# A change to a kernel

A Trainium2 kernel in raw Bass. Each change is traced through the code before it is run; then its result is given, and at the end why.

## The inputs

From the reference program:

~~~python
D_MODEL = 1024
BATCH = 1
SEQ = 256
DEPTH = 1
GRID_W = 64
CTX_LEN = 256
MIX_W = D_MODEL
POOL_W = MIX_W // 2
SSM_W = MIX_W - POOL_W
POOL_WINDOWS = (2, 4, 8, 16)
POOL_GROUPS = len(POOL_WINDOWS)
POOL_GW = POOL_W // POOL_GROUPS
SSM_GROUP = 16
SSM_GROUPS = SSM_W // SSM_GROUP
SSM_STATE = 64
N_EXPERTS = 32
N_EXPERT_GROUPS = 4
EXPERTS_PER_GROUP = N_EXPERTS // N_EXPERT_GROUPS
TOP_K = 2
D_EXPERT = D_MODEL // 2
ROUTE_BLOCK = 128
EPS = 1e-6
DT_MIN = 0.001
DT_MAX = 0.1
N_MOD = 6
kernel_name = "hybrid_pool_s5_moe_prefix_dit"
_drawn_inputs = setup_inputs
def setup_inputs(seed: int = 0) -> dict:
    key = jax.random.key(seed)
    ks = jax.random.split(key, 32)
    nrm = lambda k, shape, s: jax.random.normal(k, shape, jnp.float32) * s
    D = D_MODEL
    G, P, I = SSM_GROUPS, SSM_STATE, SSM_GROUP
    a_im_init = jnp.broadcast_to(math.pi * jnp.arange(P, dtype=jnp.float32), (DEPTH, 2, G, P))
    return {
        "x": nrm(ks[0], (BATCH, SEQ, D), 1.0),
        "c": nrm(ks[1], (BATCH, D), 1.0),
        "ctx": nrm(ks[2], (BATCH, CTX_LEN, D), 1.0),
        "c_ctx": nrm(ks[3], (D,), 1.0),
        "w_mod": nrm(ks[4], (DEPTH, D, N_MOD * D), 0.5 * D ** -0.5),
        "b_mod": nrm(ks[5], (DEPTH, N_MOD * D), 0.02),
        "g_mix": 1.0 + nrm(ks[6], (DEPTH, D), 0.02),
        "g_ffn": 1.0 + nrm(ks[7], (DEPTH, D), 0.02),
        "w_in": nrm(ks[8], (DEPTH, D, MIX_W), D ** -0.5),
        "w_out": nrm(ks[9], (DEPTH, MIX_W, D), MIX_W ** -0.5),
        "w_pool": nrm(ks[10], (DEPTH, POOL_GROUPS, POOL_GW, POOL_GW), POOL_GW ** -0.5),
        "s_pool": 1.0 + nrm(ks[11], (DEPTH, POOL_W), 0.02),
        "ssm_a_re": -0.5 + nrm(ks[12], (DEPTH, 2, G, P), 0.01),
        "ssm_a_im": a_im_init + nrm(ks[13], (DEPTH, 2, G, P), 0.01),
        "ssm_log_dt": jax.random.uniform(ks[14], (DEPTH, 2, G), jnp.float32, math.log(DT_MIN), math.log(DT_MAX)),
        "ssm_b_re": nrm(ks[15], (DEPTH, 2, G, P, I), (2 * I) ** -0.5),
        "ssm_b_im": nrm(ks[16], (DEPTH, 2, G, P, I), (2 * I) ** -0.5),
        "ssm_c_re": nrm(ks[17], (DEPTH, 2, G, I, P), (2 * P) ** -0.5),
        "ssm_c_im": nrm(ks[18], (DEPTH, 2, G, I, P), (2 * P) ** -0.5),
        "ssm_d": nrm(ks[19], (DEPTH, SSM_W), 1.0),
        "w_glu": nrm(ks[20], (DEPTH, SSM_W, SSM_W), SSM_W ** -0.5),
        "b_glu": nrm(ks[21], (DEPTH, SSM_W), 0.02),
        "w_router": nrm(ks[22], (D, N_EXPERTS), D ** -0.5),
        "b_router": nrm(ks[23], (N_EXPERTS,), 0.01),
        "w_gate": nrm(ks[24], (DEPTH, N_EXPERTS, D, D_EXPERT), D ** -0.5),
        "w_up": nrm(ks[25], (DEPTH, N_EXPERTS, D, D_EXPERT), D ** -0.5),
        "w_down": nrm(ks[26], (DEPTH, N_EXPERTS, D_EXPERT, D), D_EXPERT ** -0.5),
        "g_final": 1.0 + nrm(ks[27], (D,), 0.02),
    }
def setup_inputs(seed=0):
    import zlib
    import numpy as np
    out = dict(_drawn_inputs(seed))
    spreads = {}
    factors = {'ctx': 47.864,
     'c_ctx': 29.344,
     'g_mix': 3.061,
     's_pool': 3.651,
     'ssm_a_re': 62.56,
     'ssm_a_im': 19.977,
     'ssm_log_dt': 27.597,
     'ssm_b_re': 24.272,
     'ssm_b_im': 29.68,
     'ssm_c_re': 58.885,
     'ssm_c_im': 23.416,
     'b_glu': 46.817,
     'g_final': 9.646,
     'g_ffn': 4.044}
    for name, (base, spread) in spreads.items():
        noise = np.random.default_rng([zlib.crc32(name.encode()), seed]).standard_normal(out[name].shape)
        drawn = base * np.exp(spread * noise) if base else spread * noise
        out[name] = __import__('jax').numpy.asarray(drawn.astype(out[name].dtype))
    for name, factor in factors.items():
        out[name] = (out[name] * factor).astype(out[name].dtype)
    return out
~~~

## The kernel

This version passes the check below. Parts that the changes do not touch are left out, as marked.

~~~python
import itertools
from contextlib import ExitStack
import numpy as np
import concourse.bass as bass
from concourse import mybir
ALU = mybir.AluOpType
ACT = mybir.ActivationFunctionType
AX = mybir.AxisListType
F32 = mybir.dt.float32
I32 = mybir.dt.int32
P = 128
GRID = 64
WINDOWS = (2, 4, 8, 16)
L = 8
SG = 16
# ... lines 16 to 24 left out
C_ID, C_UP, C_ONE, C_IOTA, C_STACK, C_COLS = 0, 128, 256, 384, 512, 544
V_C, V_CC, V_GM, V_GF, V_SP, V_D, V_BG, V_B2, V_A = 0, 8, 16, 24, 32, 36, 40, 44, 52
V_COLS = V_A + 3 * 32
# ... lines 28 to 35 left out
def pooling_matrices():
    t = np.arange(P)
    m = np.zeros((P, len(WINDOWS), P), np.float32)
    for g, w in enumerate(WINDOWS):
        row, at = t // GRID, t % GRID
# ... lines 41 to 44 left out
def hybrid_block(nc, x, ctx, w_mod, columns, ssm_bc, b_mod_rows, w_in, w_out, w_pool, w_glu, w_router, b_router,
                 w_gate, w_up, w_down, g_final, consts, pool_consts, out):
    D = x.shape[2]
    KD = D // P
    T = x.shape[1]
    NT = T // P
    NE = w_router.shape[1]
    NGRP = 4
    EPG = NE // NGRP
    F = w_gate.shape[3]
# ... lines 55 to 57 left out
    GP = 16
    with ExitStack() as stack:
# ... lines 60 to 62 left out
        def S(name):
            if name not in sems:
                sems[name] = stack.enter_context(nc.semaphore(name))
            return sems[name]
        wts = sb("wts", 2 * 12288)
        ra = sb("ra", 8192)
        rc = sb("rc", 8192)
        cb = sb("cb", 4096)
        ut = sb("ut", 2048)
# ... lines 72 to 74 left out
        vt = sb("vt", V_COLS)
# ... lines 76 to 81 left out
        pairs = sb("pairs", 2, I32)
        ms, rstd, mhalf = small[:, 0:4], small[:, 4:8], small[:, 8:9]
        ms2, rstd2 = small[:, 12:16], small[:, 16:20]
        ps = stack.enter_context(nc.psum_tensor("ps", [P, 8, 512], F32))
        ident = cst[:, C_ID:C_ID + P]
        upper = cst[:, C_UP:C_UP + P]
        ones = cst[:, C_ONE:C_ONE + P]
# ... lines 89 to 94 left out
        WBs = wts[:, 12288:16384].rearrange("p (k n) -> p k n", k=KD)
# ... lines 96 to 99 left out
        tC, tD = ra[:, 3072:3328], ra[:, 3328:3584]
        wpool = lam[:, 0:512].rearrange("p (g n) -> p g n", g=4)
        wo_pool = wts[:, 8192:12288].rearrange("p (k n) -> p k n", k=4)
        wo_ssm = wts[:, 12288:16384].rearrange("p (k n) -> p k n", k=4)
        wglu = wts[:, 16384:18432].rearrange("p (k n) -> p k n", k=4)
        cat = wts[:, 18432:20480].rearrange("p (k t) -> p k t", k=KD)
        xc = ra[:, 0:4096].rearrange("p (t d) -> p t d", t=4)
        hT = ra[:, 4096:8192].rearrange("p (k t) -> p k t", k=KD)
        U8 = ra[:, 0:2048].rearrange("p (g q h c) -> p g q h c", g=8, q=4, h=2)
        SS = wts[:, 20480:24576]
        HP = ra[:, 2048:4096].rearrange("p (r g c) -> p r g c", r=2, g=DG)
# ... lines 111 to 113 left out
        CT = cb[:, 1024:2048].rearrange("p (d r g j) -> p d r g j", d=2, r=2, g=GP)
        BC = cb[:, 0:2048]
        pmat = cb[:, 512:1024].rearrange("p (g t) -> p g t", g=4)
# ... lines 117 to 123 stand in the diff
        LP = lam[:, :].rearrange("p (k r g) -> p k r g", k=9, r=2)
        PW = ps[:, 7, :].rearrange("p (d r g s) -> p d r g s", d=2, r=2, g=GP)
        LPv = LP.rearrange("p k r (d g) -> p d r g k", d=2)
        silc = sil[:, :].rearrange("p (k m) -> p k m", k=KD)
        MC = mcol[:, :].rearrange("p (v k q) -> p v k q", v=6, k=KD)
        wrt = wr[:, 0:KD * NE].rearrange("p (k e) -> p k e", k=KD)
        acc = cb[:, 0:2048]
        ysb = rc[:, 0:1024]
        ysum = rc[:, 1024:2048].rearrange("p (q t c) -> p q t c", q=4, t=L)
        G = rc[:, 2048:3072].rearrange("p (q t c) -> p q t c", q=4, t=L)
        sg = rc[:, 3072:4096].rearrange("p (q t c) -> p q t c", q=4, t=L)
        g1b = ra[:, 6144:7168]
        sh2b = ra[:, 7168:8192]
        gffb = ra[:, 4096:5120]
        g2b = ra[:, 6144:7168]
        gfb = r2[:, 0:1024]
        A2b = rc[:, 0:1024]
# ... lines 141 to 161 left out
        CBv = cb[:, 2048:4096].rearrange("p (d r g m) -> p d r g m", d=2, r=2, g=GP)
# ... lines 163 to 183 left out
        cpart = aux[:, 64:96]
# ... lines 185 to 193 left out
        u_dram = nc.dram_tensor("u_scratch", [P, 2048], F32).ap()
        row_dram = nc.dram_tensor("row_scratch", [2, 2048], F32).ap()
        block = stack.enter_context(nc.Block())
        def gu_load(eng, b, e, half, which="gate up"):
            at = slice(4 * F * half, 4 * F * half + 4 * F)
            for name, dst, src in (("gate", Wg, w_gate), ("up", Wu, w_up)):
                if name in which:
                    eng.dma_start(dst[b].rearrange("p k f -> p (k f)")[:, at],
                                  src[0, e].rearrange("(p k) f -> p (k f)", k=KD)[:, at]).then_inc(S(f"gu_in{b}{half}"), 16)
        def down_load(eng, four, half, which=range(4)):
            at = slice(2 * D * half, 2 * D * half + 2 * D)
            for j in which:
                eng.dma_start(Wd[j].rearrange("p k d -> p (k d)")[:, at],
                              w_down[0, four(j)].rearrange("(p k) d -> p (k d)", k=FC)[:, at]).then_inc(S(f"down_in{half}"), 16)
        def down_load_one(eng, four, f):
            for j in range(4):
                eng.dma_start(Wd[j][:, f, :], w_down[0, four(j)].rearrange("(p k) d -> p k d", k=FC)[:, f, :]).then_inc(S(f"down_one{f}"), 16)
# ... lines 211 to 214 left out
        def _(sp):
            sp.dma_start(vt[:, :], columns).then_inc(S("vec_in"), 16)
            sp.dma_start(modrow[0:97:32], b_mod_rows.rearrange("j (r n) -> j r n", r=3)).then_inc(S("bmod_in"), 16)
# ... lines 218 to 221 left out
            sp.dma_start(BC, ssm_bc).then_inc(S("bc_in"), 16)
            for k in range(KD):
                if k == KD - 1:
# ... lines 225 to 231 stand in the diff
                if r == 1:
                    sp.wait_ge(S("mod_used"), {8: 3, 9: 8, 10: 2}.get(n, n - 2))
                sp.dma_start(wm[n % 3], w_mod[0, k * P:(k + 1) * P, 2048 * r:2048 * (r + 1)]).then_inc(S(f"wmod_in{n % 3}"), 16)
            def last_third(j, gate):
                cols = slice(2048 * 2 + D * gate, 2048 * 2 + D * gate + D)
                sp.dma_start(wm2[j].rearrange("p (a n) -> p a n", a=2),
                             w_mod[0, 2 * j * P:2 * (j + 1) * P, cols].rearrange("(a p) n -> p a n", a=2)).then_inc(S(f"wblock_in{j}"), 16)
            for k in range(3):
# ... lines 240 to 258 stand in the diff
            sp.dma_start(wo_pool, w_out_v[:, 0:4, :]).then_inc(S("wo_pool_in"), 16)
# ... lines 260 to 263 left out
            sp.wait_ge(S("u_pool_mm"), NT)
            sp.dma_start(wglu, w_glu[0].rearrange("(k p) n -> p k n", p=P)).then_inc(S("wglu_in"), 16)
            sp.wait_ge(S("gff_row"), 16)
            sp.dma_start(gffb, row_dram[1:2, 0:D].broadcast_to([P, D])).then_inc(S("gff_in"), 16)
# ... lines 268 to 270 left out
            sp.dma_start(ra[:, 6144:8192], row_dram[0:1].broadcast_to([P, 2048])).then_inc(S("g1_in"), 16)
# ... lines 272 to 278 left out
            for j in range(4):
                sp.wait_ge(S("mod2_used"), 2 * j + 2)
# ... lines 281 to 285 left out
            down_load(sp, lambda j: j, 0, (3,))
# ... lines 287 to 293 stand in the diff
            gu_load(sp, 1, 1, 0)
# ... lines 295 to 301 left out
            def second_two(i):
                for b in range(2):
                    for half in range(2):
                        sp.wait_ge(S("gu_half"), 8 * i + 2 * b + half + 1)
                        gu_load(sp, b, (4 * i + 2 + b) % NE, half)
            def downs(i, half):
                sp.wait_ge(S("down_mm" if half else "down_half"), 4 * i if half else i)
                down_load(sp, lambda j: (4 * i + j) % NE, half)
# ... lines 310 to 316 left out
            sp.wait_ge(S("passes_ready"), 1)
            last_four = sp.value_load(pairs[0:1, 0:1], min_val=NE // 4 - 1, max_val=NE - 1)
# ... lines 319 to 323 left out
            downs(last_four, 0)
            second_two(last_four)
            sp.wait_ge(S("down_mm"), 4 * last_four)
            for f in (2, 3):
                down_load_one(sp, lambda j: (4 * last_four + j) % NE, f)
# ... lines 329 to 333 left out
        def _(gp):
            gp.memset(cb[:, 2048:4096], 0.0).then_inc(S("cb_zero"), 1)
            gp.wait_ge(S("mhalf_set"), 1)
            for t in range(4):
                gp.wait_ge(S("ss_ready"), t + 1)
# ... lines 339 to 353 stand in the diff
                ins.then_inc(S("pw_step"), 1)
# ... lines 355 to 358 left out
            t = ut[:, 0:1024].rearrange("p (g s j) -> p g s j", g=8, s=L)
            for rr, h in ((0, 1), (1, 0), (1, 1)):
                g = slice(8 * h, 8 * h + 8)
                pr = LPv[:, 1, 0, g, 0:L].unsqueeze(3).broadcast_to([P, 8, L, SG])
                pi = LPv[:, 1, 1, g, 0:L].unsqueeze(3).broadcast_to([P, 8, L, SG])
                br_ = Br[:, 1, 0, g].unsqueeze(2).broadcast_to([P, 8, L, SG])
                bi_ = Br[:, 1, 1, g].unsqueeze(2).broadcast_to([P, 8, L, SG])
                gp.tensor_tensor(SA[:, 1, rr, g], pr, bi_ if rr else br_, ALU.mult)
# ... lines 367 to 372 stand in the diff
                if k:
# ... lines 374 to 388 left out
            gp.sem_inc(S("pw_ready"), 1)
            gp.wait_ge(S("mo_powers"), 1)
# ... lines 391 to 397 stand in the diff
                    gp.dma_start(gfb, g_final.rearrange("(a d) -> a d", a=1).broadcast_to([P, D])).then_inc(S("gf_in"), 16)
# ... lines 399 to 402 left out
                if t == NT - 1:
                    gp.wait_ge(S("gate_mm"), 1)
                    gp.wait_ge(S("passes_ready"), 1)
# ... lines 406 to 408 left out
        def _(pe):
            def mod_chunk(r, k, bank):
                n = r * KD + k
                if k == 0:
                    pe.wait_ge(S("bmod_in"), 16)
# ... lines 414 to 425 left out
            def mod_turn(r, bank):
                pe.wait_ge(S("modrow"), r + 1)
# ... lines 428 to 430 left out
            def turn_sa(at):
# ... lines 432 to 439 left out
                if at >= 2:
                    pe.wait_ge(S("st_copy"), at - 1)
# ... lines 442 to 445 left out
            def turn_x(k):
                if k >= 2:
                    pe.wait_ge(S("xt_copy"), k - 1)
# ... lines 449 to 481 left out
            def lag_kernels(d):
                pe.wait_ge(S("cb_ready"), 1)
                pe.wait_ge(S("sa_ready"), 4)
                if d == 0:
                    pe.wait_ge(S("xt_copy"), KD)
# ... lines 487 to 490 left out
                for q in range(4):
                    for r in range(2):
                        for g in range(4):
                            mm = pe.matmul(ps[32 * g:32 * g + 32, KK_BANK[d], 128 * q:128 * q + 128], CBv[:, d, r, 4 * q + g, :],
# ... lines 495 to 503 left out
            def u_ssm(q):
                if q >= 2:
                    pe.wait_ge(S("u_ssm_ev"), q - 1)
                for k in range(KD):
# ... lines 508 to 514 stand in the diff
                        turn_sa(9 + k if k < 3 else 8 + k)
                    elif q == 1 and k in (0, 2):
                        turn_sa(14 + k // 2)
# ... lines 518 to 528 stand in the diff
                    d, r = n // 2 % 2, n % 2
                    if n < 2:
                        pe.wait_ge(S("u_ssm_ev"), 3 + n)
# ... lines 532 to 535 left out
                    for g in range(8):
                        gpair = 8 * h + g
                        for a in range(2):
                            grp = 2 * gpair + a
                            mm = pe.matmul(ps[64 * a:64 * a + 64, S_BANK[n % 3], 64 * g:64 * g + 64],
                                           ST[:, h, d, r, g, 64 * a:64 * a + 64],
                                           U8[:, grp % 8, grp // 8].rearrange("p h c -> p (h c)"),
# ... lines 543 to 549 stand in the diff
            for k in range(3):
                mod_chunk(1, k, 6)
            u_ssm(2)
            u_ssm(3)
            pe.wait_ge(S("st_copy"), 16)
            state_inputs(0)
# ... lines 556 to 568 stand in the diff
                for t in range(NT):
                    at = 256 * (g % 2) + P * t
                    mm = pe.matmul(ps[:, 2 + g // 2, at:at + P], uP[:, t, P * g:P * g + P], pmat[:, g, :],
# ... lines 572 to 586 left out
            def mix_pool(n, ks=range(4)):
                for k in ks:
                    mm = pe.matmul(ps[:, n, :], cat[:, k, P * (n // 2):P * (n // 2) + P],
                                   wo_pool[:, k, 512 * (n % 2):512 * (n % 2) + 512], start=(k == 0), stop=False)
                return mm
# ... lines 592 to 596 left out
            for m in range(4):
# ... lines 598 to 606 left out
                if m < 3:
                    mix_pool(2, (m,))
            mm.then_inc(S("y_mm"), 1)
            mix_pool(2, (3,))
            mix_pool(3, (0,))
            pe.wait_ge(S("ysb_ready"), 1)
# ... lines 613 to 619 stand in the diff
                if q == 0:
                    pe.wait_ge(S("ysum_ready"), 4)
                for m in range(4):
                    mm = pe.matmul(ps[:, 4 + m // 2, 256 * (m % 2):256 * (m % 2) + 256], wglu[:, q, P * m:P * m + P],
                                   G[:, q].rearrange("p t c -> p (t c)"), start=(q == 0 and m % 2 == 0), stop=(q == 3),
# ... lines 625 to 640 stand in the diff
                    mm = pe.matmul(ps[:, n, :], ident, x2[:, t, 512 * (n % 2):512 * (n % 2) + 512], start=True, stop=False,
# ... lines 642 to 650 left out
            def logits(t):
                for k in range(KD):
# ... lines 653 to 656 left out
                    mm = pe.matmul(ps[:, 4 + t, 0:NE], xaT[:, t, k, :], wrt[:, k, :], start=(k == 0), stop=(k == KD - 1))
                mm.then_inc(S("logit_mm"), 1)
            pe.wait_ge(S("wo_ssm_in"), 16)
            for n in range(4):
                for k in range(4):
                    if n == 0:
# ... lines 663 to 672 stand in the diff
            turn_rows(1, 1)
# ... lines 674 to 683 stand in the diff
            pe.matmul(counts[:, 0:2 * NE], upper, msk.rearrange("p t e -> p (t e)"), start=True, stop=False, skip_group_check=True)
            pe.matmul(counts[:, 2 * NE:4 * NE], ones, msk.rearrange("p t e -> p (t e)"), start=False, stop=True,
# ... lines 686 to 699 left out
            pe.wait_ge(S("slots"), 1)
# ... lines 701 to 708 stand in the diff
                    pe.wait_ge(S("gu_copy"), 4 * i + j - 1)
# ... lines 710 to 758 left out
            def four(i, last):
                gate_up(i, 0)
                gate_up(i, 1)
                turn_hidden(i, 0)
                gate_up(i, 2)
                turn_hidden(i, 1)
                gate_up(i, 3)
                pe.wait_ge(S("out_copy"), 4 * i + 4)
                pe.wait_ge(S("pt_copy"), i + 1)
                scatter(0)
                turn_hidden(i, 2)
                turn_hidden(i, 3)
                scatter(1)
                turn_gates(i)
                down(i, last)
                if not last:
                    pe.wait_ge(S("slots"), i + 2)
# ... lines 776 to 782 stand in the diff
            pe.wait_ge(S("pt_copy"), last_four + 2)
            scatter(0, True)
            pe.wait_ge(S("out_copy"), 4 * last_four + 8)
# ... lines 786 to 789 left out
        def _(act):
# ... lines 791 to 798 left out
            act.activation(silc[:, :, 0:2].rearrange("p k q -> p q k"), vt[:, V_C:V_C + 16].rearrange("p (q k) -> p q k", q=2),
                           ACT.Silu).then_inc(S("sil_ready"), 1)
            act.dma_start(row_dram[1, 0:D].rearrange("(p k) -> p k", k=KD), columns[:, V_GF:V_GF + KD]).then_inc(S("gff_row"), 16)
            for t in range(4):
# ... lines 803 to 805 left out
                act.activation(ut[:, 0:1024], xc[:, t, :], ACT.Square, accum_out=ms[:, t:t + 1]).then_inc(S("ss_ready"), 1)
# ... lines 807 to 812 stand in the diff
                act.copy(ST[:, n // 2 % 2, n // 8, n // 4 % 2, 4 * (n % 2):4 * (n % 2) + 4, :],
                         ps[:, at % 2, :].rearrange("p (g m) -> p g m", g=4)).then_inc(S("st_copy"), 1)
            def copy_xt(k):
                act.wait_ge(S("x_t"), k + 1)
                act.activation(hT[:, k, :], ps[:, 5 + k % 2, :], ACT.Copy, scale=vt[:, V_GM + k:V_GM + k + 1]).then_inc(S("xt_copy"), 1)
# ... lines 818 to 823 left out
            for at in range(2, 7):
                copy_st(at)
            def mod_rows(r, bank):
                act.wait_ge(S("mod_used"), KD * (r + 1))
                act.copy(modrow[:, r, :], ps[:, bank, :]).then_inc(S("modrow"), 1)
            def mod_columns(bank):
# ... lines 830 to 834 left out
                mm.then_inc(S("mod_col"), 1)
                for j in (0, 1):
                    mm = act.copy(o[:, j], v[:, j, :, 0:2])
                mm.then_inc(S("mod_col"), 1)
# ... lines 839 to 842 left out
            act.wait_ge(S("mod_col"), 2)
            for k in range(4):
                for q in (1, 0):
                    act.activation(hT[:, k, 256 * (1 - q):256 * (2 - q)], hT[:, k, 256 * (1 - q):256 * (2 - q)],
                                   ACT.Identity, bias=MC[:, 0, k, q:q + 1], scale=MC[:, 1, k, q:q + 1]).then_inc(S("ht_ready"), 1)
                if k != 1:
                    copy_st(9 + (k + 1) // 2)
            for at in (12, 13):
                copy_st(at)
# ... lines 852 to 862 stand in the diff
                    d, r = n // 2 % 2, n % 2
                    v = ps[:, S_BANK[n % 3], :].rearrange("p (g n) -> p g n", g=8)
                    at = 32 * r + 16 * d + 8 * h
                    dst = SSv[:, :, at:at + 8].rearrange("p n g -> p g n")
                    if d == 0:
                        mm = act.copy(dst, v)
                    else:
                        act.copy(dst[:, :, 0:NC], v[:, :, 0:NC][:, :, ::-1])
                        mm = act.copy(dst[:, :, NC:2 * NC], v[:, :, NC:2 * NC][:, :, ::-1])
# ... lines 872 to 875 left out
            for at in (14, 15):
                copy_st(at)
# ... lines 878 to 880 left out
            def toeplitz(ts):
                for t in ts:
                    if t:
                        act.dma_start(TT[0:SG * t, t, :], KT[SG * (L - 1 - t):SG * (L - 1), 0, :]).then_inc(S("toep_in"), 16)
                    act.dma_start(TT[SG * t:P, t, :], KT[0:SG * (L - t), 1, :]).then_inc(S("toep_in"), 16)
            take_states(0)
            act.wait_ge(S("kt_t"), 2)
            for d in range(2):
                act.copy(KT[:, d, :], ps[:, d, :]).then_inc(S("kt_ready"), 1)
            act.wait_ge(S("kt_ready"), 2)
# ... lines 891 to 895 left out
            act.wait_ge(S("modrow"), 2)
            act.dma_start(row_dram[0].rearrange("(j n) -> j n", j=4), modrow[0:97:32, 1, :]).then_inc(S("mod1_row"), 16)
            def up_copy(t):
                act.wait_ge(S("u_pool_mm"), t + 1)
                act.copy(uP[:, t, :], ps[:, t, :]).then_inc(S("uP_copy"), 1)
# ... lines 901 to 903 left out
            act.copy(pT, ps[:, 2:4, :].rearrange("p a (g t) -> p (a g) t", g=2)).then_inc(S("pT_copy"), 1)
# ... lines 905 to 914 left out
            for q in range(4):
                act.wait_ge(S("ysum_ready"), q + 1)
                act.activation(G[:, q], ysum[:, q], ACT.Gelu_apprx_tanh).then_inc(S("gelu"), 1)
            for m in range(4):
                act.wait_ge(S("glu_mm"), m // 2 + 1)
                act.activation(sg[:, m], ps[:, 4 + m // 2, 256 * (m % 2):256 * (m % 2) + 256].rearrange("p (t c) -> p t c", t=L),
                               ACT.Sigmoid, bias=vt[:, V_BG + m:V_BG + m + 1]).then_inc(S("sig_ready"), 1)
            act.wait_ge(S("shift_mm"), 1)
            act.copy(cvec, ps[:, 6, 0:NE]).then_inc(S("shift_copy"), 1)
            def square(t):
                act.wait_ge(S("x2_ready"), t + 1)
                act.activation(ra[:, 4096:5120], x2[:, t, :], ACT.Square, accum_out=ms2[:, t:t + 1]).then_inc(S("ss2_ready"), 1)
# ... lines 927 to 938 left out
            act.wait_ge(S("gate_mm"), 1)
            act.copy(g2b, ps[:, 6:8, :].rearrange("p a n -> p (a n)")).then_inc(S("g2_ready"), 1)
            GATHER = (6, 7, 5, 6)
            def take_gathered(n, r):
                act.wait_ge(S("gather_mm"), n + r + 1)
                act.copy(xm[:, 2 * r:2 * r + 2], ps[:, GATHER[r], :].rearrange("p (k e s) -> p k e s", k=2, e=4)).then_inc(S("xm_ready"), 1)
# ... lines 945 to 952 left out
            def four(i):
                take_gathered(4 * i, 2)
                take_gathered(4 * i, 3)
                take_gate_up(i, 0)
                take_gate_up(i, 1)
                silu(i, 0)
                take_gate_up(i, 2)
                silu(i, 1)
                take_gate_up(i, 3)
                silu(i, 2)
                silu(i, 3)
                act.wait_ge(S("pt_turn"), i + 1)
                act.copy(PT, ps[:, 5, 0:T].rearrange("p (t n) -> p t n", t=NT)).then_inc(S("pt_copy"), 1)
            for r in range(2):
# ... lines 967 to 975 stand in the diff
            four(last_four)
            for t in range(NT):
# ... lines 978 to 980 left out
                act.activation(ra[:, 4096:5120], ps[:, 2 * t:2 * t + 2, :].rearrange("p a n -> p (a n)"), ACT.Square,
# ... lines 982 to 987 left out
        def _(dve):
# ... lines 989 to 1044 left out
            dve.sem_inc(S("lp_ready"), 1)
            dve.wait_ge(S("bc_in"), 16)
# ... lines 1047 to 1058 left out
            dve.sem_inc(S("bbar_ready"), 1)
            def table(dst, m, d, rr, h, negative, done):
                g = slice(8 * h, 8 * h + 8)
                pr = PW[:, d, 0, g].unsqueeze(3).broadcast_to([P, 8, L, SG])
                pi = PW[:, d, 1, g].unsqueeze(3).broadcast_to([P, 8, L, SG])
                mr_ = m[:, d, 0, g].unsqueeze(2).broadcast_to([P, 8, L, SG])
                mi_ = m[:, d, 1, g].unsqueeze(2).broadcast_to([P, 8, L, SG])
# ... lines 1066 to 1073 left out
                    link(tt(o, o, t, ALU.add if rr else ALU.subtract))
                dve.sem_inc(S(done), 1)
# ... lines 1076 to 1087 stand in the diff
            for r in range(2):
                dve.tensor_copy(PW[:, 0, r], LPv[:, 0, r, :, 1:L + 1])
                link(dve.tensor_copy(PW[:, 1, r], LPv[:, 1, r, :, 1:L + 1][:, :, ::-1]))
            take_kernels(0)
            dve.sem_inc(S("mo_powers"), 1)
            MOv = MO.rearrange("p d r g (s j) -> p d r g s j", s=L)
            dve.wait_ge(S("sa_t"), 10)
            for rr, h in itertools.product(range(2), range(2)):
                table(MOv, CT, 0, rr, h, rr == 1, "mo_half")
# ... lines 1097 to 1100 left out
            for rr, h in itertools.product(range(2), range(2)):
                table(MOv, CT, 1, rr, h, rr == 1, "mo_half")
            dve.sem_inc(S("mo_ready"), 1)
# ... lines 1104 to 1166 left out
            def mod_sum(k, gate):
                dve.wait_ge(S(f"wblock_in{k // 2}"), 16 * (gate + 2))
                w = silc[:, k, 0:1]
                src = wm2[k // 2][:, D * (k % 2):D * (k % 2) + D]
                dst = acc[:, D * gate:D * gate + D]
                if k == 0:
                    dve.tensor_scalar(dst, src, w, None, ALU.mult).then_inc(S("mod2_used"), 1)
                else:
                    dve.wait_ge(S("mod2_used"), KD * gate + k)
# ... lines 1176 to 1203 stand in the diff
                tmp = g1x[t][:, at:at + n]
                v = ps[:, 2 * t:2 * t + 2, :].rearrange("p a n -> p (a n)")[:, at:at + n]
                link(tt(tmp, v, g1b[:, at:at + n], ALU.mult))
                return tt(x2[:, t, at:at + n], x2[:, t, at:at + n], tmp, ALU.add)
            def rows(t, half):
                dve.wait_ge(S("rstd2_ready"), t + 1)
                ks = slice(4 * half, 4 * half + 4)
                dve.scalar_tensor_tensor(h2P[:, t, ks].rearrange("p k q -> p q k"), hn[t].rearrange("p (q k) -> p q k", k=KD)[:, :, ks],
                                         rstd2[:, t:t + 1], sh2b.rearrange("p (q k) -> p q k", k=KD)[:, :, ks],
                                         ALU.mult, ALU.add).then_inc(S("h2_rows"), 1)
            def scaled(t, at, n):
                tt(hn[t][:, at:at + n], x2[:, t, at:at + n], A2b[:, at:at + n], ALU.mult).then_inc(S("xa_ready"), 1)
            def logit(t):
                dve.wait_ge(S("rstd2_ready"), t + 1)
                dve.wait_ge(S("shift_copy"), 1)
                dve.wait_ge(S("logit_mm"), t + 1)
                dve.scalar_tensor_tensor(lg[:, t], ps[:, 4 + t, 0:NE], rstd2[:, t:t + 1], cvec, ALU.mult, ALU.add).then_inc(S("logits"), 1)
            dve.wait_ge(S("a2b_ready"), 1)
# ... lines 1222 to 1279 left out
            dve.wait_ge(S("gate_mm"), 1)
            tt(Pm, iota4, columns(posx, slice(0, 4)), ALU.is_equal).then_inc(S("slots"), 1)
# ... lines 1282 to 1286 left out
            dve.tensor_scalar(pairs[:, 0:1], best[:, 1:2], float(NE // 4), float(NE // 4 - 1), ALU.mult, ALU.add).then_inc(S("passes_ready"), 1)
# ... lines 1288 to 1295 left out
            dve.wait_ge(S("passes_ready"), 1)
            last_four = dve.value_load(pairs[0:1, 0:1], min_val=NE // 4 - 1, max_val=NE - 1)
# ... lines 1298 to 1314 left out
            dve.sem_inc(S("out_copy"), 4)
# ... lines 1316 to 1365 left out
~~~

## The check

Each version is built for the chip and then run in the instruction-level simulator with its race detector on. The run must end, and the outputs must be finite and agree with the reference within bounds. A version can fail by a data race, a semaphore race, a deadlock, NaN or inf, wrong values, a read of memory that it has not written, or a refusal by the build. The simulator fills memory that was never written with NaN and refuses most reads of bytes that still belong to an earlier tile.

## Change 1, to the kernel above

~~~diff
--- before.py
+++ after.py
@@ -117,7 +117,7 @@
         uP = cb[:, 2048:3072].rearrange("p (t n) -> p t n", t=NT)
         pT = cb[:, 3072:4096].rearrange("p (g t) -> p g t", g=4)
         tmpv = ut[:, 1024:2048].rearrange("p (n w) -> p n w", w=32)
-        UTs = ut[:, :].rearrange("p (s q h c) -> p s q h c", s=L, q=4, h=2)
+        UTs = ut[:, :].rearrange("p (w s q h c) -> p w s q h c", w=2, s=L, q=2, h=2)
         KS = cb[:, 2048:3072].rearrange("p (d q s j) -> p d q s j", d=2, q=4, s=L)
         KT = ra[:, 2048:3072].rearrange("p (d n) -> p d n", d=2)
         modrow = mr[:, :].rearrange("p (r n) -> p r n", r=3)
@@ -225,7 +225,8 @@
                     sp.wait_ge(S("mod_used"), 1)
                 sp.dma_start(wm0[k], w_mod[0, k * P:(k + 1) * P, 0:2048]).then_inc(S(f"wblock_in{k}"), 16)
             w_in_v = w_in[0].rearrange("(k p) n -> p k n", p=P)
-            sp.dma_start(WBs, w_in_v[:, :, 512:1024]).then_inc(S("win_ssm_in"), 16)
+            for k in (0, 4):
+                sp.dma_start(WBs[:, k:k + 4], w_in_v[:, k:k + 4, 512:1024]).then_inc(S(f"win_ssm_in{k}"), 16)
             sp.dma_start(WBp, w_in_v[:, :, 0:512]).then_inc(S("win_pool_in"), 16)
             def mod_chunk(r, k):
                 n = r * KD + k
@@ -240,19 +241,19 @@
                 mod_chunk(1, k)
             w_out_v = w_out[0].rearrange("(k p) n -> p k n", p=P)
             for h in range(2):
-                sp.wait_ge(S(f"u_out{h}"), 16 * 2)
-                at = slice(128 * h, 128 * h + 128)
+                if h == 1:
+                    sp.wait_ge(S("u_ssm_mm"), 4)
+                    sp.dma_start(wo_ssm, w_out_v[:, 4:8, :]).then_inc(S("wo_ssm_in"), 16)
+                sp.wait_ge(S(f"u_out{h}"), 16)
                 for s in range(L):
-                    sp.dma_start(ra[SG * s:SG * (s + 1), 0:2048].rearrange("i (g n) -> i g n", g=8)[:, :, at],
-                                 u_dram.rearrange("(g i) (s n) -> s i g n", g=8, s=L)[s][:, :, at]).then_inc(S(f"u8_in{h}"), 16)
+                    sp.dma_start(ra[SG * s:SG * (s + 1), 0:2048].rearrange("i (g n) -> i g n", g=8)[:, :, 128 * h:128 * h + 128],
+                                 u_dram.rearrange("(g i) (w s n) -> w s i g n", g=8, w=2, s=L)[h, s]).then_inc(S(f"u8_in{h}"), 16)
                 for k in range(3 + 3 * h, min(6 + 3 * h, KD)):
                     mod_chunk(1, k)
                 if h == 0:
                     sp.wait_ge(S("mo_powers"), 1)
                     sp.wait_ge(S("pw_ready"), 1)
                     sp.dma_start(wpool, w_pool[0].rearrange("g c d -> c g d")).then_inc(S("wpool_in"), 16)
-            sp.wait_ge(S("u_ssm_mm"), 4)
-            sp.dma_start(wo_ssm, w_out_v[:, 4:8, :]).then_inc(S("wo_ssm_in"), 16)
             sp.wait_ge(S("mod_used"), 14)
             last_third(0, 0)
             sp.wait_ge(S("s_mm"), 8)
@@ -287,7 +288,7 @@
             sp.wait_ge(S("mix_pool"), 1)
             for half in range(2):
                 down_load(sp, lambda j: j, half, (0,))
-            sp.wait_ge(S("mod2_used"), 2 * KD)
+            sp.wait_ge(S("mod2_used"), KD + 6)
             gu_load(sp, 0, 0, 0, "gate")
             gu_load(sp, 0, 0, 1, "gate")
             sp.wait_ge(S("mix_mm"), 4)
@@ -339,15 +340,6 @@
                 gp.tensor_scalar(ms[:, t:t + 1], ms[:, t:t + 1], 1.0 / D, EPS, ALU.mult, ALU.add).then_inc(S("ms_ready"), 1)
                 gp.wait_ge(S("ms_ready"), t + 1)
                 gp.tensor_tensor(rstd[:, t:t + 1], ms[:, t:t + 1], mhalf, ALU.pow).then_inc(S("rstd_ready"), 1)
-            gp.wait_ge(S("bc_in"), 16)
-            gp.wait_ge(S("cb_zero"), 1)
-            for a in range(2):
-                for r in range(2):
-                    for d in range(2):
-                        gp.tensor_scalar(CBv[64 * a:64 * a + 64, d, r, :, 16 * a:16 * a + 16], CT[64 * a:64 * a + 64, d, r],
-                                         1.0 if r == 0 else -1.0, None, ALU.mult).then_inc(S("cb_part"), 1)
-                        gp.wait_ge(S("cb_part"), 4 * a + 2 * r + d + 1)
-            gp.sem_inc(S("cb_ready"), 1)
             steps = [0]
             def step(ins):
                 steps[0] += 1
@@ -367,6 +359,12 @@
                 step(gp.tensor_tensor(t, pi, br_ if rr else bi_, ALU.mult))
                 step(gp.tensor_tensor(SA[:, 1, rr, g], SA[:, 1, rr, g], t, ALU.add if rr else ALU.subtract))
                 gp.sem_inc(S("sa_ready_pool"), 1)
+            gp.wait_ge(S("mod_col"), 2)
+            gp.wait_ge(S("xt_copy"), KD)
+            for k in range(4, KD):
+                for q in (1, 0):
+                    v = hT[:, k, 256 * (1 - q):256 * (2 - q)]
+                    gp.tensor_scalar(v, v, MC[:, 1, k, q:q + 1], MC[:, 0, k, q:q + 1], ALU.mult, ALU.add).then_inc(S("ht_pool"), 1)
             gp.wait_ge(S("sa_ready"), 4)
             pr, pi = LP[:, 8, 0, :], LP[:, 8, 1, :]
             for k in range(6):
@@ -391,7 +389,16 @@
             gp.dma_start(pmat, pool_consts.rearrange("p (g t) -> p g t", g=4)).then_inc(S("pmat_in"), 16)
             gp.dma_start(wrt, w_router.rearrange("(k p) e -> p k e", p=P)).then_inc(S("wr_in"), 16)
             gp.dma_start(ctmp, w_router.rearrange("(p k) e -> p k e", k=KD)).then_inc(S("wr2_in"), 16)
-            gp.wait_ge(S("mod2_used"), 2 * KD)
+            def mod_bias(gate):
+                gp.wait_ge(S("mod2_used"), KD * gate + KD)
+                for n in range(2):
+                    j = 2 * gate + n
+                    a = acc[32 * j:32 * j + 1, 512 * j:512 * j + 512]
+                    gp.tensor_tensor(a, a, modrow[32 * j:32 * j + 1, 2, :], ALU.add).then_inc(S("mod2_sum"), 1)
+                    gp.wait_ge(S("mod2_sum"), j + 1)
+            gp.wait_ge(S("bmod_in"), 16)
+            mod_bias(0)
+            mod_bias(1)
             gp.dma_start(brb, b_router.rearrange("(a d) -> a d", a=1).broadcast_to([P, NE])).then_inc(S("br_in"), 16)
             for t in range(2 * NT):
                 if t == NT:
@@ -508,7 +515,8 @@
                     if q == 0 and k < 4:
                         pe.wait_ge(S("ht_ready"), 2 * k + 2)
                     elif q == 0:
-                        pe.wait_ge(S("ht_dve"), 2 * k - 6)
+                        pe.wait_ge(S("win_ssm_in4"), 16)
+                        pe.wait_ge(S("ht_pool"), 2 * k - 6)
                     mm = pe.matmul(ps[:, 4 + q % 2, :], WBs[:, k, P * q:P * q + P], hT[:, k, :],
                                    start=(k == 0), stop=(k == KD - 1))
                     if q == 0 and k in (1, 2, 4, 5):
@@ -518,11 +526,12 @@
                     elif q == 1 and k == 5:
                         lag_kernels(1)
                 mm.then_inc(S("u_ssm_mm"), 1)
-            def u_pool(t):
-                for k in range(KD):
+            def u_pool(t, ks):
+                for k in ks:
                     mm = pe.matmul(ps[:, t, :], hT[:, k, 256 + P * t:256 + P * t + P], WBp[:, k, :],
                                    start=(k == 0), stop=(k == KD - 1))
-                mm.then_inc(S("u_pool_mm"), 1)
+                if k == KD - 1:
+                    mm.then_inc(S("u_pool_mm"), 1)
             def state_inputs(h):
                 pe.wait_ge(S(f"u8_in{h}"), 16 * L)
                 for n in range(4 * h, 4 * h + 4):
@@ -543,7 +552,7 @@
                                            start=True, stop=True, skip_group_check=True)
                     mm.then_inc(S("s_mm"), 1)
             lag_kernels(0)
-            pe.wait_ge(S("win_ssm_in"), 16)
+            pe.wait_ge(S("win_ssm_in0"), 16)
             u_ssm(0)
             u_ssm(1)
             pe.wait_ge(S("ks_copy"), 1)
@@ -556,13 +565,14 @@
             turn_kernels()
             for k in range(3, 6):
                 mod_chunk(1, k, 6)
+            pe.wait_ge(S("kt_ready"), 2)
+            pe.wait_ge(S("win_pool_in"), 16)
+            u_pool(0, range(4))
             state_inputs(1)
+            u_pool(0, range(4, KD))
             for k in range(6, KD):
                 mod_chunk(1, k, 6)
-            pe.wait_ge(S("kt_ready"), 2)
-            pe.wait_ge(S("win_pool_in"), 16)
-            u_pool(0)
-            u_pool(1)
+            u_pool(1, range(KD))
             pe.wait_ge(S("pmat_in"), 16)
             pe.wait_ge(S("uP_copy"), NT)
             for g in range(4):
@@ -613,7 +623,14 @@
             for t in range(L):
                 mm = pe.transpose(ps[:, 4 + t // 4, 128 * (t % 4):128 * (t % 4) + 128], ysb[:, P * t:P * t + P], ident)
             mm.then_inc(S("y_t"), 1)
-            mix_pool(3, range(1, 4)).then_inc(S("mix_pool"), 1)
+            mix_pool(3, (1,))
+            def modulation(gate):
+                pe.wait_ge(S("mod2_sum"), 2 * gate + 2)
+                for h in range(2):
+                    j = 2 * gate + h
+                    mm = pe.matmul(ps[:, 6 + h, :], ones, acc[:, 512 * j:512 * j + 512], start=True, stop=True)
+                return mm
+            modulation(0).then_inc(S("scale_mm"), 1)
             pe.wait_ge(S("wglu_in"), 16)
             for q in range(4):
                 pe.wait_ge(S("gelu"), q + 1)
@@ -625,16 +642,7 @@
                                    skip_group_check=True)
                     if q == 3 and m % 2:
                         mm.then_inc(S("glu_mm"), 1)
-            pe.wait_ge(S("shift_prod"), 1)
-            pe.matmul(ps[:, 6, 0:NE], ones, cpart, start=True, stop=True).then_inc(S("shift_mm"), 1)
-            def modulation(gate, h):
-                j = 2 * gate + h
-                pe.matmul(ps[:, 6 + h, :], ones[32 * j:32 * j + 1, :], modrow[32 * j:32 * j + 1, 2, :], start=True, stop=False)
-                return pe.matmul(ps[:, 6 + h, :], ones, acc[:, 512 * j:512 * j + 512], start=False, stop=True)
-            pe.wait_ge(S("mod2_used"), KD)
-            modulation(0, 1)
-            pe.wait_ge(S("shift_copy"), 1)
-            modulation(0, 0).then_inc(S("scale_mm"), 1)
+            mix_pool(3, (2, 3)).then_inc(S("mix_pool"), 1)
             def start_outputs(t):
                 pe.wait_ge(S("x2_ready"), t + 1)
                 for n in (2 * t, 2 * t + 1):
@@ -663,10 +671,15 @@
                         pe.wait_ge(S("cat_ssm"), k + 1)
                     mm = pe.matmul(ps[:, n, :], cat[:, 4 + k, P * (n // 2):P * (n // 2) + P],
                                    wo_ssm[:, k, 512 * (n % 2):512 * (n % 2) + 512], start=False, stop=(k == 3))
+                    if n == 0 and k == 3:
+                        pe.wait_ge(S("a2b_ready"), 1)
+                        pe.wait_ge(S("shift_prod"), 1)
+                        pe.matmul(ps[:, 6, 0:NE], ones, cpart, start=True, stop=True).then_inc(S("shift_mm"), 1)
                     if n == 3 and k == 1:
                         turn_rows(0, 0)
                         turn_rows(0, 1)
                 mm.then_inc(S("mix_mm"), 1)
+            pe.wait_ge(S("shift_copy"), 1)
             turn_rows(1, 0)
             pe.wait_ge(S("wr_in"), 16)
             logits(0)
@@ -674,10 +687,7 @@
             logits(1)
             start_outputs(0)
             start_outputs(1)
-            pe.wait_ge(S("mod2_used"), 2 * KD)
-            pe.wait_ge(S("a2b_ready"), 1)
-            modulation(1, 0)
-            modulation(1, 1).then_inc(S("gate_mm"), 1)
+            modulation(1).then_inc(S("gate_mm"), 1)
             pe.wait_ge(S("score"), 1)
             pe.wait_ge(S("chosen"), 1)
             counts = ps[:, 5, 0:4 * NE]
@@ -701,8 +711,6 @@
             pe.wait_ge(S("h2_rows"), NT)
             gather(0)
             gather(1)
-            pe.wait_ge(S("passes_ready"), 1)
-            last_four = pe.value_load(pairs[0:1, 0:1], min_val=NE // 4 - 1, max_val=NE - 1)
             def gate_up(i, j):
                 b = j % 2
                 if j >= 2:
@@ -776,7 +784,10 @@
                     for r in range(2):
                         pe.wait_ge(S("out_copy"), 4 * i + 5 + r)
                         gather(r)
-            with pe.Fori(0, last_four) as i:
+            four(0, False)
+            pe.wait_ge(S("passes_ready"), 1)
+            last_four = pe.value_load(pairs[0:1, 0:1], min_val=NE // 4 - 1, max_val=NE - 1)
+            with pe.Fori(1, last_four) as i:
                 four(i, False)
             four(last_four, True)
             pe.wait_ge(S("out_copy"), 4 * last_four + 6)
@@ -807,6 +818,14 @@
             for t in range(4):
                 act.wait_ge(S("rstd_ready"), t + 1)
                 act.mul(xc[:, t, :], xc[:, t, :], rstd[:, t:t + 1]).then_inc(S("xn_ready"), 1)
+            act.wait_ge(S("bc_in"), 16)
+            act.wait_ge(S("cb_zero"), 1)
+            for a in range(2):
+                for r in range(2):
+                    for d in range(2):
+                        mm = act.mul(CBv[64 * a:64 * a + 64, d, r, :, 16 * a:16 * a + 16], CT[64 * a:64 * a + 64, d, r],
+                                     1.0 if r == 0 else -1.0)
+            mm.then_inc(S("cb_ready"), 1)
             def copy_st(at):
                 n = TURNS[at]
                 act.wait_ge(S("sa_t"), at + 1)
@@ -852,11 +871,12 @@
             def u_evacuate(q):
                 act.wait_ge(S("u_ssm_mm"), q + 1)
                 for h in range(2):
-                    mm = act.copy(UTs[:, :, q, h, :], ps[:, 4 + q % 2, 256 * h:256 * h + 256].rearrange("p (c s) -> p s c", s=L))
+                    mm = act.copy(UTs[:, q // 2, :, q % 2, h, :], ps[:, 4 + q % 2, 256 * h:256 * h + 256].rearrange("p (c s) -> p s c", s=L))
                 mm.then_inc(S("u_ssm_ev"), 1)
-                act.wait_ge(S("u_ssm_ev"), q + 1)
-                act.dma_start(u_dram.rearrange("p (s q n) -> p s q n", s=L, q=4)[:, :, q],
-                              ut[:, :].rearrange("p (s q n) -> p s q n", s=L, q=4)[:, :, q]).then_inc(S(f"u_out{q // 2}"), 16)
+                if q % 2:
+                    act.wait_ge(S("u_ssm_ev"), q + 1)
+                    at = slice(1024 * (q // 2), 1024 * (q // 2) + 1024)
+                    act.dma_start(u_dram[:, at], ut[:, at]).then_inc(S(f"u_out{q // 2}"), 16)
             def take_states(h):
                 for n in range(4 * h, 4 * h + 4):
                     act.wait_ge(S("s_mm"), n + 1)
@@ -967,9 +987,12 @@
                 take_gathered(0, r)
             act.wait_ge(S("zeroed"), 2)
             act.sem_inc(S("pt_copy"), 1)
+            four(0)
+            for r in range(2):
+                take_gathered(4, r)
             act.wait_ge(S("passes_ready"), 1)
             last_four = act.value_load(pairs[0:1, 0:1], min_val=NE // 4 - 1, max_val=NE - 1)
-            with act.Fori(0, last_four) as i:
+            with act.Fori(1, last_four) as i:
                 four(i)
                 for r in range(2):
                     take_gathered(4 * i + 4, r)
@@ -1076,12 +1099,6 @@
             for rr, h in SA_ORDER:
                 table(SA, Br, 0, rr, h, False, "sa_ready")
             table(SA, Br, 1, 0, 0, False, "sa_ready")
-            dve.wait_ge(S("mod_col"), 2)
-            dve.wait_ge(S("xt_copy"), KD)
-            for k in range(4, KD):
-                for q in (1, 0):
-                    v = hT[:, k, 256 * (1 - q):256 * (2 - q)]
-                    dve.tensor_scalar(v, v, MC[:, 1, k, q:q + 1], MC[:, 0, k, q:q + 1], ALU.mult, ALU.add).then_inc(S("ht_dve"), 1)
             def take_kernels(d):
                 dve.wait_ge(S("kk_mm"), d + 1)
                 dve.tensor_copy(KS[:, d].rearrange("p q s j -> p (q s j)"), ps[:, KK_BANK[d], :]).then_inc(S("ks_copy"), 1)
@@ -1176,28 +1193,28 @@
                     dve.scalar_tensor_tensor(dst, src, w, dst, ALU.mult, ALU.add).then_inc(S("mod2_used"), 1)
             dve.wait_ge(S("window_mm"), 1)
             dve.wait_ge(S("hp_ready"), 1)
-            for k in range(6):
+            for k in range(KD):
                 mod_sum(k, 0)
             dve.wait_ge(S("y_t"), 1)
             yv = ps[:, 4:6, :].rearrange("p a (t q c) -> p q (a t) c", t=4, q=4)
             for q in range(4):
-                dve.scalar_tensor_tensor(ysum[:, q], UTs[:, :, q, 1, :], vt[:, V_D + q:V_D + q + 1], yv[:, q],
+                dve.scalar_tensor_tensor(ysum[:, q], UTs[:, q // 2, :, q % 2, 1, :], vt[:, V_D + q:V_D + q + 1], yv[:, q],
                                          ALU.mult, ALU.add).then_inc(S("ysum_ready"), 1)
-            for k in range(6, KD):
-                mod_sum(k, 0)
+            for k in range(2):
+                mod_sum(k, 1)
+            dve.wait_ge(S("scale_mm"), 1)
+            dve.wait_ge(S("gff_in"), 16)
+            dve.scalar_tensor_tensor(A2b.rearrange("p (k q) -> p k q", k=KD), ps[:, 6:8, :].rearrange("p a (k q) -> p (a k) q", q=P), 1.0,
+                                     gffb.rearrange("p (q k) -> p k q", k=KD), ALU.add, ALU.mult).then_inc(S("a2b_ready"), 1)
+            for k in range(2, 4):
+                mod_sum(k, 1)
             dve.wait_ge(S("wr2_in"), 16)
             dve.wait_ge(S("sh2c_in"), 16)
             link(tt(ctmp, ctmp, sh2c.unsqueeze(2).broadcast_to([P, KD, NE]), ALU.mult))
             dve.tensor_reduce(cpart, ctmp.rearrange("p k e -> p e k"), AX.X, ALU.add).then_inc(S("shift_prod"), 1)
-            for k in range(4):
-                mod_sum(k, 1)
             for m in range(4):
                 dve.wait_ge(S("sig_ready"), m + 1)
                 tt(cat[:, 4 + m, :].rearrange("p (c t) -> p t c", t=L), G[:, m], sg[:, m], ALU.mult).then_inc(S("cat_ssm"), 1)
-            dve.wait_ge(S("scale_mm"), 1)
-            dve.wait_ge(S("gff_in"), 16)
-            dve.scalar_tensor_tensor(A2b.rearrange("p (k q) -> p k q", k=KD), ps[:, 6:8, :].rearrange("p a (k q) -> p (a k) q", q=P), 1.0,
-                                     gffb.rearrange("p (q k) -> p k q", k=KD), ALU.add, ALU.mult).then_inc(S("a2b_ready"), 1)
             for k in range(4, KD):
                 mod_sum(k, 1)
             def residual(t, at, n):
~~~

### Trace

**Step 1. Hunks.**
- `UTs` becomes (w s q h c); the evacuation, the `u_dram` store, the U8 loads and `ysum` follow it.
- The `WBs` load splits in two: `win_ssm_in0` and `win_ssm_in4`.
- `wo_ssm` loads earlier; `u_out{h}` is awaited at 16.
- The gate load waits `KD + 6`, not `2 * KD`.
- The CBv fill moves from Pool to ACT; hT k=4..7 moves from DVE to Pool (`ht_pool`).
- Pool adds the bias into `acc` (`mod2_sum`).
- `u_pool(0)` is split around `state_inputs(1)`.
- `modulation` and the shift matmul (banks 6, 7) change order, and so do the DVE sums and A2b.
- PE and ACT peel pass 0 and read `passes_ready` later.

**Step 2. u layout.** 2048 = 2·8·2·2·32, so c=32. `UTs[:, q // 2, :, q % 2, h, :]` is [P, 8, 32], equal to the source `p s c`. For q=1 the store is `ut[:, 0:1024]`, one DMA, so `u_out0` reaches 16, which is the awaited value. For q=3 it is columns 1024:2048. The load view `(g i) (w s n)` gives n=128 and i=16; `[h, s]` is [16, 8, 128], and the target slice is [16, 8, 128]. In U8, columns 128h..128h+127 of each g are q=2h and 2h+1, in (q h c) order. The values land where they did before. `u8_in{h}` counts 8·16 = `16 * L`.

Could a scratch in `ut` now collide? Pool's `t = ut[:, 0:1024]` is last used before `ht_pool`. PE needs `ht_pool` 2..8 for q=0, and ACT writes after `u_ssm_mm`. That orders it. The body of `table` hides its scratch, but the old layout wrote both halves of `ut` at q=0 while the MO tables could run, so a scratch there would already have met it.

**Step 3. hT on Pool.** Pool waits `mod_col` 2 and `xt_copy` 8, then makes eight increments; k=4 needs 2 and k=7 needs 8, matching `2 * k - 6`. ACT owns k<4. The scalars are [P,1] fp32 operands. Each Pool core works on its own partitions and PE waits on completion. Pool's SA tables come first, so turns 10 and 11 at k=1, 2 cannot wait on a Pool stuck behind them.

What did DVE lose with its `mod_col` and `xt_copy` waits? `take_kernels(0)` waits `kk_mm` 1, which PE issues after `xt_copy` 8. The rewrite of PW in bank 7 loses `mod_col`. The r=0 modulation bank is left out. PW fills all 512 columns of bank 7 and `table` reads it for the SA tables in the same period, so that bank is an unlikely home for it.

**Step 4. CBv on ACT.** Each `act.mul` maps [64, 16, 16] to [64, 16, 16], after `bc_in` and `cb_zero`. Only the last one increments `cb_ready`; ACT is strict FIFO, and the eight outputs are disjoint. PE waits `cb_ready` in `lag_kernels`. Of Pool, the ACT work placed before it needs only `rstd_ready`, which does not wait for `cb_ready`, and no cycle shows.

**Step 5. WBs and wo_ssm.** `win_ssm_in0` covers k=0..3 and `win_ssm_in4` is awaited at q=0, k=4. `wo_ssm` overlays `WBs`, and its load still waits `u_ssm_mm` 4, after which nothing reads WBs. `u_out1` also follows `u_ssm_mm` 4, so SP does not block itself.

**Step 6. The split u_pool(0).** Bank 0 opens with k=0..3, then `state_inputs(1)` runs with `start=True`, then k=4..7 accumulate. The Trainium skill's PSUM page says a second `first_mm` in the same bank × quadrant clears the first group's bits. Is bank 0 in `S_BANK`? The tuple is left out. `n < 2` waits `u_ssm_ev` 3 and 4, which points to banks 4 and 5 for the first two. For the third, the old order wrote `state_inputs(1)` before `kt_ready`, while the kernels lay in banks 0 and 1. A third bank of 0 or 1 would have threatened those. The printed lines favour another bank. `kt_ready` is now awaited before bank 0 opens. `u_pool_mm` is incremented only when k ends at 7, so twice, and ACT's `modrow` 2 wait gets its r=1 chunks before `u_pool(1)`.

**Step 7. Bias and modulation.** Pool waits `mod2_used` 8, then adds at partitions 0 and 32, columns 0:512 and 512:1024; later 16, partitions 64 and 96, columns 1024:2048. `ones` sums all partitions, so each bias counts once. DVE writes the other gate's columns meanwhile. PE waits `mod2_sum` 2 and 4.

Who still reads bank 6 when `modulation(0)` writes? The r=1 chunks: ACT waits `modrow` 2 before any `up_copy`, and PE waits `uP_copy`. Bank 7's PW is read for MO, which the y matmuls consume after `mo_ready`.

A2b overlays `ysb`, which PE has read by `y_t`. The shift matmul waits `a2b_ready`, so DVE has left banks 6 and 7; `modulation(1)` follows the `shift_copy` wait. `turn_rows(0, ·)` runs before that wait with its bank unseen; `shift_copy` is placed just before `turn_rows(1, 0)`, which fits bank 6 beginning only there.

**Step 8. Cycles.** DVE: eight gate-0 sums, `y_t`, ysum, two gate-1 sums, `scale_mm`. PE: `y_t`, `mod2_sum` 2, `scale_mm`, then gelu. Of these, Pool's bias for `mod2_sum` 2 needs only the eight sums. A2b and `shift_prod` precede `cat_ssm` on DVE, and PE asks for them after `cat_ssm` 4. ACT's `shift_mm` wait follows its sigmoids. No cycle shows.

**Step 9. Early gate load.** At `KD + 6` = 14, blocks 0..2 are free; `Wg[0]` against `wm2[3]` is left out. A2b and `cat_ssm` precede sums 4..7, so they are still covered. Later loads follow `mix_mm` 4, which needs `turn_rows(0, ·)`, hence DVE's scaled rows after its last sum.

**Step 10. Peeling.** `four(0)` plus `Fori(1, last_four)` plus `four(last_four)` covers the same passes, since the minimum is 7. ACT adds `take_gathered(4, r)`, as the loop did for i=0. Does pass 0 lean on `passes_ready`? Gather 2 uses bank 5, where `counts` lay; DVE's lines between `slots` and `passes_ready` are left out and might read it. `slots` 1 comes after the positions.

**Step 11. Weighing.** No printed line shows a fault. The riskiest new access is the `modulation(0)` write of bank 6, closed by `act.wait_ge(S("modrow"), 2)` ahead of `uP_copy`. The residual risk is a data race in unseen banks: counts in bank 5, or `Wg[0]` against the last block. The forecast is a pass.

Verdict before the run: it passes the check (chance of passing: 66 in 100).

### Result

The version passed the check. It also gave the right result on a Trainium2 chip.

## Why change 1 passed

A near version failed with a semaphore race:

~~~text
SemaphoreRace: PE (I-781) waits for semaphore $117 win_ssm_in >= 16, which can be met by SP (I-69) (incremented it to 16) and also by SP (I-70) (incremented it to 32): on hardware the wait may pass after either.
~~~

From that version to this one:

~~~diff
--- before.py
+++ after.py
@@ -227,5 +227,5 @@
             w_in_v = w_in[0].rearrange("(k p) n -> p k n", p=P)
             for k in (0, 4):
-                sp.dma_start(WBs[:, k:k + 4], w_in_v[:, k:k + 4, 512:1024]).then_inc(S("win_ssm_in"), 16)
+                sp.dma_start(WBs[:, k:k + 4], w_in_v[:, k:k + 4, 512:1024]).then_inc(S(f"win_ssm_in{k}"), 16)
             sp.dma_start(WBp, w_in_v[:, :, 0:512]).then_inc(S("win_pool_in"), 16)
             def mod_chunk(r, k):
@@ -516,5 +516,5 @@
                         pe.wait_ge(S("ht_ready"), 2 * k + 2)
                     elif q == 0:
-                        pe.wait_ge(S("win_ssm_in"), 32)
+                        pe.wait_ge(S("win_ssm_in4"), 16)
                         pe.wait_ge(S("ht_pool"), 2 * k - 6)
                     mm = pe.matmul(ps[:, 4 + q % 2, :], WBs[:, k, P * q:P * q + P], hT[:, k, :],
@@ -553,5 +553,5 @@
                     mm.then_inc(S("s_mm"), 1)
             lag_kernels(0)
-            pe.wait_ge(S("win_ssm_in"), 16)
+            pe.wait_ge(S("win_ssm_in0"), 16)
             u_ssm(0)
             u_ssm(1)
~~~

The result holds where the `WBs` load becomes two DMAs. The first brings k = 0..3, the second k = 4..7. `S(f"win_ssm_in{k}")` gives each its own semaphore, so `pe.wait_ge(S("win_ssm_in0"), 16)` before `u_ssm(0)` can be met only by the first load, and `pe.wait_ge(S("win_ssm_in4"), 16)` at q = 0, k = 4 only by the second.

The near version put both loads on `win_ssm_in`. The message names the pair: the PE wait for 16 (I-781) can be met by SP I-69 or by SP I-70, so it may pass after either. If I-70 satisfies it, the k = 0..3 matmuls can read weights that have not landed. Its other wait, for 32, needs both loads in full and is not the wait that the message names.

The rule comes from the message, and the Trainium skill's DMA page supports it: a DMA's engines finish independently, completion is not FIFO per issuing engine, and increments of two DMAs in flight on one semaphore can fill the count for the earlier one. That the near version reads stale weights on a chip was not run. The kernel before the change used one DMA and one wait for 16, so nothing else could meet it.

The trace in hindsight. The forecast was right. Step 5 decided this place: it gave `win_ssm_in0` k=0..3 and placed the `win_ssm_in4` wait at q=0, k=4, which is correct, but it did not say why one shared semaphore would fail. Steps 3, 6, 7, 9 and 10 rested partly on left-out lines: the r=0 modulation bank, `S_BANK`, the bank of `turn_rows`, `Wg[0]` against `wm2[3]`, and DVE's lines after `slots`. The pass shows no fault reported there in the simulated run; the correct result on the chip is one observation, and neither prints those lines.

To carry over. When one DMA load is split so that compute can start on the first part, check that each part has its own semaphore, or that the later part's increment is ordered after the wait or after the first part's increment, because otherwise a wait for 16 on a shared one can be met by the other part's completion.
